# A change to a kernel

A Trainium2 kernel in raw Bass. Each change is traced through the code before it is run; then its result is given, and at the end why.

## The inputs

From the reference program:

~~~python
D_MODEL = 1024
BATCH = 1
SEQ = 512
DEPTH = 2
CHUNK = 64
N_META = 16
ROPE_THETA = 500000.0
ROPE_FRACTION = 4
NORM_EPS = 1e-6
HGRN_HEADS = 4
HGRN_HEAD_DIM = 128
HGRN_WIDTH = HGRN_HEADS * HGRN_HEAD_DIM
ATT_HEADS = 8
ATT_KV_HEADS = 2
ATT_HEAD_DIM = 64
ATT_GROUP = ATT_HEADS // ATT_KV_HEADS
ATT_WIDTH = ATT_HEADS * ATT_HEAD_DIM
ATT_KV_WIDTH = ATT_KV_HEADS * ATT_HEAD_DIM
IDX_HEADS = 8
IDX_HEAD_DIM = 32
TOPK_MAX = 256
Q_BLOCK = 128
N_BRANCHES = 2
N_GROUPS = 4
EXPERTS_PER_GROUP = 8
N_EXPERTS = N_GROUPS * EXPERTS_PER_GROUP
EXPERT_TOP_K = 2
EXPERT_FF = D_MODEL // 4
IN_SPLITS = (HGRN_WIDTH, HGRN_WIDTH, HGRN_WIDTH, HGRN_WIDTH,
             ATT_WIDTH, ATT_KV_WIDTH, ATT_KV_WIDTH,
             IDX_HEADS * IDX_HEAD_DIM, IDX_HEAD_DIM, IDX_HEADS,
             D_MODEL, D_MODEL)
IN_WIDTH = sum(IN_SPLITS)
kernel_name = "hybrid_hgrn2_dsa_hiermoe_streaming"
_drawn_inputs = setup_inputs
def setup_inputs(seed: int = 0) -> dict:
    key = jax.random.key(seed)
    ks = jax.random.split(key, 20)
    f32 = jnp.float32
    nrm = lambda k, shape, s: jax.random.normal(k, shape, f32) * s
    D = D_MODEL
    return {
        "x": nrm(ks[0], (BATCH, SEQ, D), 1.0),
        "meta_tokens": nrm(ks[1], (N_META, D), 1.0),
        "mix_norm_g": 1.0 + nrm(ks[2], (DEPTH, D), 0.02),
        "w_in": nrm(ks[3], (DEPTH, D, IN_WIDTH), D ** -0.5),
        "hgrn_lb_logits": nrm(ks[4], (DEPTH, HGRN_WIDTH), 0.5),
        "hgrn_norm_g": 1.0 + nrm(ks[5], (DEPTH, HGRN_WIDTH), 0.02),
        "idx_k_norm_g": 1.0 + nrm(ks[6], (DEPTH, IDX_HEAD_DIM), 0.02),
        "w_branch_hgrn": nrm(ks[7], (DEPTH, HGRN_WIDTH, D), HGRN_WIDTH ** -0.5),
        "w_branch_dsa": nrm(ks[8], (DEPTH, ATT_WIDTH, D), ATT_WIDTH ** -0.5),
        "w_out": nrm(ks[9], (DEPTH, D, D), D ** -0.5),
        "ffn_norm_g": 1.0 + nrm(ks[10], (DEPTH, D), 0.02),
        "router_group_w": nrm(ks[11], (DEPTH, D, N_GROUPS), D ** -0.5),
        "router_group_b": nrm(ks[12], (DEPTH, N_GROUPS), 0.01),
        "router_expert_w": nrm(ks[13], (DEPTH, D, N_EXPERTS), D ** -0.5),
        "router_expert_b": nrm(ks[14], (DEPTH, N_EXPERTS), 0.01),
        "w_expert_gate": nrm(ks[15], (DEPTH, N_EXPERTS, D, EXPERT_FF), D ** -0.5),
        "w_expert_up": nrm(ks[16], (DEPTH, N_EXPERTS, D, EXPERT_FF), D ** -0.5),
        "w_expert_down": nrm(ks[17], (DEPTH, N_EXPERTS, EXPERT_FF, D), EXPERT_FF ** -0.5),
        "final_norm_g": 1.0 + nrm(ks[18], (D,), 0.02),
    }
def setup_inputs(seed=0):
    import zlib
    import numpy as np
    out = dict(_drawn_inputs(seed))
    spreads = {}
    factors = {}
    for name, (base, spread) in spreads.items():
        noise = np.random.default_rng([zlib.crc32(name.encode()), seed]).standard_normal(out[name].shape)
        drawn = base * np.exp(spread * noise) if base else spread * noise
        out[name] = __import__('jax').numpy.asarray(drawn.astype(out[name].dtype))
    for name, factor in factors.items():
        out[name] = (out[name] * factor).astype(out[name].dtype)
    return out
~~~

## The kernel

This version passes the check below. Parts that the changes do not touch are left out, as marked.

~~~python
from contextlib import ExitStack
import concourse.bass as bass
from concourse import mybir
import numpy as np
F32 = mybir.dt.float32
F32R = mybir.dt.float32r
I32 = mybir.dt.int32
U8 = mybir.dt.uint8
ALU = mybir.AluOpType
ACT = mybir.ActivationFunctionType
AX = mybir.AxisListType.X
P = 128
D = 1024
KC = D // P
SEQ, NMETA = 512, 16
LT = SEQ + NMETA
# ... lines 17 to 25 stand in the diff
IH, ID = 8, 32
NG, EPG = 4, 8
NE = NG * EPG
FF = D // 4
SLOTS = 64
# ... lines 31 to 33 left out
REPL, HIDDEN, SENT, NEG = -3e38, -2e38, 3e38, -1e30
SCALAR_MIN = -3e38
INITS = 10
C_HQ, C_HF, C_HI, C_HG, C_AQ, C_AK, C_IK, C_GA, C_GB = 0, 512, 1024, 1536, 2048, 2560, 3072, 3112, 4136
# ... lines 38 to 46 left out
LEVELS = 8
# ... lines 48 to 54 left out
    jobs, last = [], {}
# ... lines 56 to 63 left out
        last[c] = add(*[(c, i) for i in range(NT)])
    add(*[(n, i) for i in range(NT) for n in ("it", "at")])
    for c in ("hf", "hq"):
        last[c] = add(*[(c, j) for j in range(HH)])
# ... lines 68 to 97 left out
    add(("rank",), ("slot",))
    return {j: n for n, j in enumerate(jobs)}, last
# ... lines 100 to 106 stand in the diff
    qb_ready=HH, kw_ready=HH, sq_ready=HH, ya_ready=1, mx_ready=40, p_ready=40, pn_ready=40, pt_used=20, mg_ready=8,
# ... lines 108 to 128 left out
def shape_constants():
# ... lines 130 to 139 left out
    lv = np.zeros((P, LEVELS, P), np.float32)
    lv[:, 0] = s == t
    for l in range(1, LEVELS):
        half = 2 ** (l - 1)
        lv[:, l] = (s // (2 * half) == t // (2 * half)) & (s % (2 * half) < half) & (t % (2 * half) >= half)
    cols = [
        np.eye(P), np.ones((P, P)), (s < t),
        rope(AD), rope(ID),
        np.broadcast_to(np.arange(64.0), (P, 64)), np.broadcast_to(np.arange(NBLK, dtype=float), (P, NBLK)),
        np.broadcast_to(np.arange(NE, dtype=float), (P, NE)),
# ... lines 150 to 158 stand in the diff
def program(nc, a, out):
    _, sizes, _ = shape_constants()
    with ExitStack() as ctx:
# ... lines 162 to 167 left out
        sem = {n: ctx.enter_context(nc.semaphore(n)) for n in PER}
# ... lines 169 to 174 left out
        r1 = sb("r1", [P, 3 * 2560])
        pr = sb("pr", [P, 4224])
        r2 = sb("r2", [P, 3168 + 1584 + 2560])
        AT = sb("AT", [P, HH, NT, P])
        sc = sb("sc", [P, NT, 4 + LT])
        vA = sb("vA", [P, NT, 2 * AD])
        S0 = sb("S", [P, HH, HD])
        ptb = sb("ptb", [P, 2, 1024])
        consts = sb("tables", [P, sum(sizes)])
# ... lines 184 to 190 stand in the diff
        yov = r1[:, 2048:3072]
        yg = r1[:, 0:4096].rearrange("p (u n) -> p u n", u=4)
        xT = r1[:, 4096:5120].rearrange("p (u c s) -> p u c s", u=2, c=KC)
# ... lines 194 to 196 left out
        am = r1[:, 7168:7296].rearrange("p (j s) -> p j s", j=2)
        xn = pr[:, 0:2048].rearrange("p (u n) -> p u n", u=2)
        kdup = pr[:, 0:1280].rearrange("p (i g r d) -> p i g r d", i=NT, g=2, r=2)
# ... lines 200 to 207 stand in the diff
        ixT = r2[:, 3168:4752].rearrange("p (c t) -> p c t", c=3)
# ... lines 209 to 221 left out
        S = [S0, ptb[:, 1, 0:HH * HD].rearrange("p (h e) -> p h e", h=HH)]
        ptq = ptb[:, :, :].rearrange("p a (b n) -> p (a b) n", b=2)
        at_ = [0]
# ... lines 225 to 232 stand in the diff
        def tiny(n):
# ... lines 234 to 240 left out
        lb, lb1, omlb, llb = tiny(HH), tiny(HH), tiny(HH), tiny(HH)
        dec = tiny(HH * NT).rearrange("p (h j) -> p h j", h=HH)
# ... lines 243 to 245 left out
        eps_t = tiny(1)
# ... lines 247 to 286 left out
        xh = rounded("x_high", "xnT", 0, KC * LT).rearrange("p (c t) -> p c t", c=KC)
        xl = rounded("x_low", "resid", 0, KC * LT).rearrange("p (c t) -> p c t", c=KC)
        yh = rounded("y_dsa_high", "r1", 0, 4 * LT).rearrange("p (c t) -> p c t", c=4)
# ... lines 290 to 295 stand in the diff
            return [x[:, 0:nk * nn].rearrange("p (c n) -> p c n", c=nk) for x in (gu_ring[:, slot, :], high, gu_low[slot])]
        def quarter(name, q):
            n = {"k3": 40, "wb": 2 * P}.get(name, P)
# ... lines 299 to 303 left out
            return slab(3)[:, u * 512:u * 512 + FF].rearrange("p (j s) -> p j s", j=2)
# ... lines 305 to 312 stand in the diff
        def bc(ap, axis, n):
            ap = ap.unsqueeze(axis)
# ... lines 315 to 322 stand in the diff
        @block.sync
        def _(sp):
# ... lines 325 to 331 left out
            with sp.Fori(0, DEPTH) as L:
# ... lines 333 to 337 left out
                def load_chunk(n, name):
# ... lines 339 to 349 left out
                    elif name[:2] == "wo":
                        c0 = 512 * int(name[2])
# ... lines 352 to 354 left out
                    else:
                        c0, nn = {"k3": (C_IK, 40), "k2": (C_AK, 512), "k1": (C_AQ, 512), "hi": (C_HI, 512),
# ... lines 357 to 409 left out
        def _(pe):
            mm, tr = nc.tensor.matmul, nc.tensor.transpose
            pe.wait_ge(sem["const_load"], 48)
            pe.wait_ge(sem["init"], INITS)
            with pe.Fori(0, DEPTH) as L:
                def at(name, k):
                    return sem[name], L * PER[name] + (START.get(name, 0) + k)
                def take(job):
                    n = JOBS[job]
                    pe.wait_ge(*at(f"free{n % 4}", n // 4))
                    return job_slab(job)
# ... lines 421 to 426 left out
                def norm_transposes(job, k0, then=None):
                    for i in range(NT):
# ... lines 429 to 435 left out
                        last.then_inc(sem["pe_done"], 1)
                def low_parts(name, q):
                    pe.wait_ge(*at("part_low", UNITS[name, q] + 1))
                def token_major(name, n, x_low, job):
                    low_parts(name, 3)
                    _, wh, wl = parts(name)
                    for i in range(NT):
                        s = take((*job, i))
                        settle(pe)
                        for c in range(KC):
                            for k, (x, w) in enumerate(((xh, wh), (xh, wl), (x_low, wh))):
                                last = mm(s[0:TS[i], 0:n], x[:, c, T0[i]:T0[i] + TS[i]], w[:, c, :],
                                          start=c == 0 and k == 0, stop=c == KC - 1 and k == 2)
                        last.then_inc(sem["pe_done"], 1)
# ... lines 450 to 456 stand in the diff
                def project(name, key, j0, n):
                    _, wh, wl = parts(name)
                    for j in range(n):
# ... lines 460 to 468 left out
                        last.then_inc(sem["pe_done"], 1)
# ... lines 470 to 479 left out
                last.then_inc(sem["pe_done"], 1)
# ... lines 481 to 483 left out
                for i in range(NT):
# ... lines 485 to 490 left out
                    tr(s[:, 256:256 + n], ikdup[0:n, i, :, :].rearrange("p r d -> p (r d)"), idn).then_inc(sem["pe_done"], 1)
# ... lines 492 to 497 left out
                    last.then_inc(sem["pe_done"], 1)
# ... lines 499 to 502 left out
                def index_scores(i, hd):
# ... lines 504 to 510 stand in the diff
                def level(hd, l):
                    s = take(("lv", hd, l))
# ... lines 513 to 522 stand in the diff
                freed(("hq", HH - 1))
                pe.wait_ge(*at("f_done", HH))
# ... lines 525 to 530 left out
                freed(("lv", HH - 1, LEVELS - 1))
                def update(j):
                    n = TS[j]
# ... lines 534 to 540 stand in the diff
                    freed(("kt", j))
                    for hd in range(HH):
                        last = mm(s[:, hd * P:(hd + 1) * P], kwT[0:n, j % 2, hd * P:(hd + 1) * P],
                                  vH[0:n, j, hd * P:(hd + 1) * P], start=True, stop=True)
                    last.then_inc(sem["pe_done"], 1)
                def output(j):
# ... lines 547 to 550 left out
                        freed(("su", j - 1))
# ... lines 552 to 558 stand in the diff
                    update(j)
                    if j > 0:
                        output(j - 1)
                output(NT - 2)
# ... lines 563 to 580 stand in the diff
                        if TS[i] <= 64:
# ... lines 582 to 591 stand in the diff
                kts = 0
                for n_, (i, g) in enumerate(groups):
# ... lines 594 to 597 left out
                    for k in range(i + 1):
# ... lines 599 to 603 left out
                        last.then_inc(sem["pe_done"], 1)
# ... lines 605 to 614 left out
                    last.then_inc(sem["pe_done"], 1)
# ... lines 616 to 630 left out
                    last.then_inc(sem["pe_done"], 1)
# ... lines 632 to 640 left out
                    last.then_inc(sem["pe_done"], 1)
# ... lines 642 to 651 left out
                last.then_inc(sem["pe_done"], 1)
# ... lines 653 to 656 left out
                last.then_inc(sem["pe_done"], 1)
# ... lines 658 to 743 left out
        def _(dve):
            V = nc.vector
            tt, ts, stt = V.tensor_tensor, V.tensor_scalar, V.scalar_tensor_tensor
# ... lines 747 to 761 left out
            with dve.Fori(0, DEPTH) as L:
# ... lines 763 to 765 left out
                def chained(ins):
                    n_[0] += 1
                    ins.then_inc(sem["dve"], 1)
                    return n_[0]
                def after(n):
                    dve.wait_ge(*at("dve", n))
                def link(ins):
                    after(chained(ins))
                def done(job):
                    dve.wait_ge(*at("pe_done", JOBS[job] + 1))
                def free(job):
                    return sem[f"free{JOBS[job] % 4}"], 1
                def freed(job):
                    dve.wait_ge(*at(f"free{JOBS[job] % 4}", JOBS[job] // 4 + 1))
                def norm_rows(k0, then=None):
# ... lines 781 to 783 left out
                    for i in range(NT):
# ... lines 785 to 789 left out
                        stt(xn[0:n, i % 2, :], h[0:n, i, :], rstd[0:n, i:i + 1], gB[0:n, :], ALU.mult, ALU.mult).then_inc(
                            sem["xn_ready"], 1)
# ... lines 792 to 798 stand in the diff
                for i in range(NT):
                    dve.wait_ge(*at("xh_ready", i + 1))
                    cols = slice(T0[i], T0[i] + TS[i])
                    tt(xl[:, :, cols], job_slab(("xt", i)).rearrange("p (c t) -> p c t", c=KC)[:, :, 0:TS[i]],
                       xh[:, :, cols].bitcast(F32), ALU.subtract).then_inc(*free(("xt", i)))
                dve.wait_ge(*at("par_load", 48))
                link(ts(llb, lb, 1e-18, None, ALU.max))
                ts(omlb, lb, -1.0, 1.0, ALU.mult, ALU.add).then_inc(sem["lb_ready"], 1)
# ... lines 807 to 836 left out
                link(tt(ik, ik, bc(ik_g, 1, NT), ALU.mult))
                rope(qtok[:, :, 768:1056].rearrange("p i (h d) -> p i h d", d=ID), 9, rope_i, 4)
# ... lines 839 to 855 stand in the diff
                    link(tt(l2, l2, l1, ALU.subtract))
                    n1 = chained(stt(l2, l2, 40.0, ov, ALU.add, ALU.subtract))
# ... lines 858 to 871 stand in the diff
                        gate_in(j + 1)
                    gate_out(j)
                def index_score(i, hd):
# ... lines 875 to 880 left out
                        dve.wait_ge(*at("rel_used", m))
# ... lines 882 to 888 stand in the diff
                    hd, l = m // 7, m % 7 + 1
# ... lines 890 to 898 stand in the diff
                    done(("lv", hd, l))
# ... lines 900 to 908 stand in the diff
                differences(0)
# ... lines 910 to 920 left out
                for hd in range(HH):
                    if hd >= 2:
# ... lines 923 to 934 stand in the diff
                    for n in range(2):
                        index_score(NT - 1, 2 * hd + n)
                dve.wait_ge(*at("ex_ready", 37))
                for j in range(NT - 1):
                    done(("ot", j - 1) if j > 1 else ("su", j))
                    s = job_slab(("su", j))
                    if j == 0:
                        V.tensor_copy(S0[:, :, :].rearrange("p h e -> p (h e)"), s[:, 0:512]).then_inc(*free(("su", j)))
                    else:
                        freed(("su", j - 1))
                        for hd in range(HH):
                            last = stt(S[j % 2][:, hd, :], S[(j - 1) % 2][:, hd, :], dec[:, hd, j:j + 1], s[:, hd * P:(hd + 1) * P], ALU.mult, ALU.add)
                        last.then_inc(*free(("su", j)))
# ... lines 948 to 954 stand in the diff
                        if hd == HH - 1:
                            last.then_inc(sem["ya_ready"], 1)
                def gated(c):
                    freed(("ga", c))
                    done(("wa", c))
                    tt(sga[:, c, :], wide(("wa", c)), sga[:, c, :], ALU.mult).then_inc(*free(("wa", c)))
                prev, rounds = {}, (TOPK + 4) // 8
                for r in range(rounds):
# ... lines 963 to 973 left out
                    for i in range(1, NT):
# ... lines 975 to 977 left out
                        prev[i] = chained(V.match_replace(s_, top8[0:TS[i], i - 1, :], s_, REPL))
                for i in range(1, NT):
# ... lines 980 to 986 stand in the diff
                    freed(("wa", c))
                settle(dve)
                def score_max(m):
# ... lines 990 to 993 left out
                    V.tensor_tensor_reduce(out=pb[0:n, hd, 0:W[i]], in0=wide(("qk", i, hd))[0:n, 0:W[i]], in1=sc[0:n, i, 4:4 + W[i]],
                                           scale=1.0, scalar=SCALAR_MIN, op0=ALU.add, op1=ALU.max,
                                           accum_out=mx[0:n, hd:hd + 1]).then_inc(*free(("qk", i, hd)))
                    freed(("qk", i, hd))
                    ts(nmx[0:n, hd:hd + 1], mx[0:n, hd:hd + 1], -AD ** -0.5, None, ALU.mult).then_inc(sem["mx_ready"], 1)
                def normalise(m):
# ... lines 1000 to 1003 left out
                    ts(pb[0:n, hd, 0:W[i]], pb[0:n, hd, 0:W[i]], pinv[0:n, hd:hd + 1], None, ALU.mult).then_inc(sem["pn_ready"], 1)
# ... lines 1005 to 1086 left out
                r_, e_, o_ = (x.rearrange("p a i -> p (a i)") for x in (rsel, esel, osel))
# ... lines 1088 to 1152 left out
        def _(act):
# ... lines 1154 to 1157 left out
            with act.Fori(0, DEPTH) as L:
# ... lines 1159 to 1161 left out
                def link(ins):
                    n_[0] += 1
                    ins.then_inc(sem["act"], 1)
                    act.wait_ge(*at("act", n_[0]))
                def done(job):
                    act.wait_ge(*at("pe_done", JOBS[job] + 1))
                def free(job):
                    return sem[f"free{JOBS[job] % 4}"], 1
                def freed(job):
                    act.wait_ge(*at(f"free{JOBS[job] % 4}", JOBS[job] // 4 + 1))
                def row_rms(weight):
                    act.dma_start(gB, a[weight][bass.ds(L, 1), :].broadcast_to([P, D])).then_inc(sem["g_load"], 16)
                    for i in range(NT):
# ... lines 1175 to 1178 left out
                            act.wait_ge(*at("cb_done", 2 * (i + 1) - 2 * NT))
# ... lines 1180 to 1188 stand in the diff
                    if (name, q) in HIGH_AFTER:
# ... lines 1190 to 1192 left out
                    cols = quarter(name, q)
                    A(high[:, :, cols], w[:, :, cols], ACT.Copy).then_inc(sem["part_high"], 1)
                act.wait_ge(*at("d_done", 0))
                act.dma_start(ik_g, a["idx_k_norm_g"][bass.ds(L, 1), :].broadcast_to([P, ID])).then_inc(sem["par_load"], 16)
                act.dma_start(rb, a["router_b"][bass.ds(L, 1), :].broadcast_to([P, 36])).then_inc(sem["par_load"], 16)
# ... lines 1198 to 1201 left out
                for i in range(NT):
                    done(("xt", i))
                    A(xh[:, :, T0[i]:T0[i] + TS[i]], job_slab(("xt", i)).rearrange("p (c t) -> p c t", c=KC)[:, :, 0:TS[i]],
                      ACT.Copy).then_inc(sem["xh_ready"], 1)
                act.wait_ge(*at("lb_ready", 1))
                A(llb, llb, ACT.Ln).then_inc(sem["lb_ln"], 1)
                for name, c0, n in (("k3", 1024, 40), ("k2", 512, 512), ("k1", 0, 512), ("hi", None, 512)):
# ... lines 1209 to 1215 left out
                    for i in range(NT if name != "k3" else 0):
                        done((name, i))
                        dst = vH[0:TS[i], i, :] if name == "hi" else qtok[0:TS[i], i, c0:c0 + n]
# ... lines 1219 to 1227 left out
                for i in range(NT):
                    done(("it", i))
                    A(ixT[:, :, T0[i]:T0[i] + TS[i]], job_slab(("it", i))[:, 0:384].rearrange("p (c t) -> p c t", c=3)[:, :, 0:TS[i]],
                      ACT.Copy).then_inc(*free(("it", i)))
                    done(("at", i))
                    A(aqk[:, :, T0[i]:T0[i] + TS[i]], job_slab(("at", i))[:, 0:768].rearrange("p (c t) -> p c t", c=6)[:, :, 0:TS[i]],
                      ACT.Copy).then_inc(*free(("at", i)))
                fb = pr[:, :].rearrange("p (k u t) -> p k u t", k=4, u=2)
                for j in range(HH):
                    e, l1, l2 = fb[:, 0, j % 2, :], fb[:, 2, j % 2, :], fb[:, 3, j % 2, :]
                    act.wait_ge(*at("e_ready", j + 1))
                    link(A(e, e, ACT.Exp))
                    A(l1, e, ACT.Ln, bias=one_t)
                    A(l2, e, ACT.Ln, bias=one_t, scale=lb[:, j:j + 1]).then_inc(sem["lnf_ready"], 1)
# ... lines 1242 to 1251 stand in the diff
                    if m >= 2:
                        act.wait_ge(*at("rel_used", m - 1))
# ... lines 1254 to 1260 stand in the diff
                level_exp(1)
                for kind, a_, b_ in mixed_jobs():
# ... lines 1263 to 1269 left out
                for hd in range(HH):
# ... lines 1271 to 1282 stand in the diff
                    A(kwT[0:n, j % 2, :], job_slab(("kt", j))[0:n, 0:512], ACT.Copy).then_inc(*free(("kt", j)))
                state_rows(0)
                for j in range(NT):
                    if j + 1 < NT - 1:
# ... lines 1287 to 1304 stand in the diff
                    done(("ga", c))
                    A(sga[:, c, :], wide(("ga", c)), ACT.Sigmoid).then_inc(*free(("ga", c)))
# ... lines 1307 to 1401 left out
                with act.If(n_over > 0):
                    with act.Fori(0, XBLK) as x:
# ... lines 1404 to 1406 left out
                        A(xgT.rearrange("p c s -> p (c s)"), slab(0)[:, 0:512], ACT.Copy).then_inc(sem["ov_xt"], 1)
                        act.wait_ge(*ov("ov_g"))
                        A(sg[:, 0, :], slab(1)[:, 0:128], ACT.Silu).then_inc(sem["ov_si"], 1)
                        act.wait_ge(*ov("ov_d"))
                        A(yov[0:SLOTS, :], slab(2)[0:SLOTS, :], ACT.Copy).then_inc(sem["ov_y"], 1)
                        act.wait_ge(*ov("ov_y"))
                        act.dma_start(yrow[bass.ds((x + NE) * SLOTS, SLOTS), :], yov[0:SLOTS, :]).then_inc(sem["ov_yd"], 16)
# ... lines 1414 to 1419 left out
            act.dma_start(gB, a["final_norm_g"].broadcast_to([P, D])).then_inc(sem["fin_g"], 16)
            for i in range(NT):
                n = TS[i]
                act.wait_ge(sem["cb_done"], (DEPTH - 1) * PER["cb_done"] + START["cb_done"] + 2 * (i + 1))
# ... lines 1424 to 1434 stand in the diff
            for r in (pr[:, :], ptb[:, :, :], AT[:, :, :, :], vA[:, :, :], S0[:, :, :]):
                G.memset(r, 0.0).then_inc(sem["init"], 1)
            pool.wait_ge(sem["init"], INITS - 1)
            G.memset(eps_t, EPS).then_inc(sem["init"], 1)
            pool.wait_ge(sem["x_load"], 16 * len(xslices))
            with pool.Fori(0, DEPTH) as L:
                def at(name, k):
                    return sem[name], L * PER[name] + (START.get(name, 0) + k)
                def low_part(name, q):
                    pool.wait_ge(*at("part_high", UNITS[name, q] + 1))
                    w, high, low = parts(name)
                    cols = quarter(name, q)
                    G.tensor_tensor(low[:, :, cols], w[:, :, cols], high[:, :, cols].bitcast(F32), ALU.subtract).then_inc(
                        sem["part_low"], 1)
                for i in range(NT):
                    pool.wait_ge(*at("cb_done", 2 * (i + 1) - 2 * NT))
                    settle(pool)
                    pool.dma_start(hrow[T0[i]:T0[i] + TS[i], :], h[0:TS[i], i, :]).then_inc(sem["h_out"], 16)
                for name in SPLIT[:SPLIT.index("hg")]:
                    for q in range(1 if name == "k3" else 4):
                        low_part(name, q)
# ... lines 1456 to 1462 stand in the diff
                with pool.If(L < 1):
                    for n in range(XBLK * SLOTS // (2 * P)):
# ... lines 1465 to 1467 left out
                pool.wait_ge(*at(*freed_at(("hq", HH - 1))))
                for m in range(HH * 7):
                    hd, l, u = m // 7, m % 7 + 1, m % 2
                    half = 2 ** (l - 1)
# ... lines 1472 to 1487 stand in the diff
                        if name == "wb":
                            pool.wait_ge(*at("yh_ready", q + 1))
                            G.tensor_tensor(yl[:, q, :], ybT[:, q, :], yh[:, q, :].bitcast(F32), ALU.subtract).then_inc(sem["yl_ready"], 1)
# ... lines 1491 to 1495 left out
                for e in range(NE):
                    pool.wait_ge(*at("t_done", e - 1))
                    settle(pool)
                    pool.indirect_dma_start(xg[0:SLOTS, e % 2, :], None, xrow, bass.IndirectOffsetOnAxis(ap=idx[:, e:e + 1], axis=0)).then_inc(
# ... lines 1500 to 1540 left out
def kernel(x, meta_tokens, mix_norm_g, w_in, hgrn_lb_logits, hgrn_norm_g, idx_k_norm_g, w_branch_hgrn,
# ... lines 1542 to 1545 left out
    consts, _, lvm = shape_constants()
# ... lines 1547 to 1563 left out
~~~

## The check

Each version is built for the chip and then run in the instruction-level simulator with its race detector on. The run must end, and the outputs must be finite and agree with the reference within bounds. A version can fail by a data race, a semaphore race, a deadlock, NaN or inf, wrong values, a read of memory that it has not written, or a refusal by the build. The simulator fills memory that was never written with NaN and refuses most reads of bytes that still belong to an earlier tile. The race detector takes semaphore waits and drains, with what follows from them, as order. Queue order serves between TensorE's matmuls and transposes, except in the row-tile case below; on another engine it does not order a compute instruction's write after an earlier compute instruction's read, whatever the distance. It also counts as data races, when nothing orders them, two engines on one PSUM bank and 32-partition quadrant, reads included; two matmuls from different row tiles of one tiling mode into one bank and quadrant; and two Pool instructions in which different Q7 cores both read or both write the same 16 partitions, the cores being counted from each operand's start partition. A wait on an engine's compute instruction covers its earlier compute instructions. Most reads of SBUF or PSUM bytes last written under another tensor's name are refused, padding included.

## Change 1, to the kernel above

~~~diff
--- before.py
+++ after.py
@@ -17,9 +17,9 @@
 DEPTH = 2
 EPS = 1e-6
 NT = 5
-T0 = [0, 80, 208, 336, 464]
-TS = [80, 128, 128, 128, 64]
-W = [80, 208, 336, 464, 528]
+T0 = [0, 16, 144, 272, 400]
+TS = [16, 128, 128, 128, 128]
+W = [16, 144, 272, 400, 528]
 TOPK = min(256, LT // 4)
 HH, HD = 4, 128
 AH, AD = 8, 64
@@ -100,7 +100,7 @@
 JOBS, LAST = plan_jobs()
 NJ = len(JOBS)
 PER_SLAB = [len([n for n in JOBS.values() if n % 4 == s]) for s in range(4)]
-DVE_OPS, ACT_OPS = 273, 14
+DVE_OPS, ACT_OPS = 277, 14
 PER = dict(
     pe_done=NJ, dve=DVE_OPS, act=ACT_OPS, ss_ready=0, rms_ready=2, xn_ready=2 * NT, ksq_ready=1,
     kn_ready=1, rope_ready=1, e_ready=HH, lnf_ready=HH, f_done=HH, rel_used=32, d_ready=32, ex_ready=37, qe_ready=28,
@@ -150,9 +150,7 @@
         np.broadcast_to(np.arange(NG, 0, -1.0), (P, NG)), np.broadcast_to(np.arange(EPG, 0, -1.0), (P, EPG)),
         np.broadcast_to(SLOTS * np.arange(1.0, KMAX + 1), (P, KMAX)),
         np.arange(P)[:, None] + np.array(T0)[None, :],
-        np.broadcast_to((np.arange(NT * P) % P != 0), (P, NT * P)),
-        np.where((s < NMETA) & (np.arange(W[0])[None] >= NMETA), NEG, 0.0),
-        np.arange(P)[:, None] % SLOTS == np.arange(SLOTS)[None],
+        np.broadcast_to(~np.isin(np.arange(LT), T0), (P, LT)),
     ]
     sizes = [c.shape[1] for c in cols]
     return np.concatenate([np.asarray(c, np.float32) for c in cols], 1), sizes, lv.reshape(P, -1)
@@ -184,7 +182,7 @@
         lvm = sb("masks_u8", [P, LEVELS, P], U8)
         small = sb("small", [P, 1300])
         qtok = r1[:, 0:NT * 1064].rearrange("p (i n) -> p i n", i=NT)
-        hq, hk, hb = (r1[:, n * 2560:(n + 1) * 2560].rearrange("p (h j t) -> p h j t", h=HH, j=NT) for n in range(3))
+        hq, hk, hb = (r1[:, n * 2560:n * 2560 + HH * LT].rearrange("p (h t) -> p h t", h=HH) for n in range(3))
         sga = r1[:, 2560:2560 + 8 * LT].rearrange("p (c t) -> p c t", c=8)
         xg = r1[:, 0:2048].rearrange("p (u n) -> p u n", u=2)
         ysb = r1[:, 2048:3072].rearrange("p (u n) -> p u n", u=2)
@@ -200,8 +198,8 @@
         ikdup = pr[:, 1280:1920].rearrange("p (i r d) -> p i r d", i=NT, r=4)
         k3f = pr[:, 2048:2048 + LT]
         rt = pr[:, 1920:4224]
-        ebuf, qe, ke = (pr[:, n * 1280:(n + 1) * 1280].rearrange("p (u t) -> p u t", u=2) for n in range(3))
-        osq = pr[:, 0:2560].rearrange("p (h t) -> p h t", h=HH)
+        ebuf, qe, ke = (pr[:, n * 2 * LT:(n + 1) * 2 * LT].rearrange("p (u t) -> p u t", u=2) for n in range(3))
+        osq = pr[:, 0:HH * LT].rearrange("p (h t) -> p h t", h=HH)
         pb = pr[:, :].rearrange("p (h t) -> p h t", h=8)
         sgb = pb
         aqk = r2[:, 0:3168].rearrange("p (c t) -> p c t", c=6)
@@ -225,8 +223,8 @@
         def const(n):
             at_[0] += sizes[n]
             return consts[:, at_[0] - sizes[n]:at_[0]]
-        ident, ones, tri, rope_a, rope_i, io64, ioblk, ioe, descg, desce, kthr, tokid, reset, mask0, fold = (
-            const(n) for n in range(15))
+        ident, ones, tri, rope_a, rope_i, io64, ioblk, ioe, descg, desce, kthr, tokid, reset = (
+            const(n) for n in range(13))
         rope_a = rope_a.rearrange("p (a i d) -> p a i d", a=2, i=NT)
         rope_i = rope_i.rearrange("p (a i d) -> p a i d", a=2, i=NT)
         at_[0] = 0
@@ -290,6 +288,8 @@
         yl = rounded("y_dsa_low", "r2", 4752, 4 * LT).rearrange("p (c t) -> p c t", c=4)
         ml = rounded("merged_low", "r1", 2560, KC * LT).rearrange("p (c t) -> p c t", c=KC)
         high_a, high_b = rounded("chunk_high_a", "dn_ring", 0, 4096), rounded("chunk_high_b", "r2", 0, 4416)
+        def first_tile(l):
+            return int(2 ** l > TS[0])
         def parts(name):
             slot, nk, nn = CHUNKS.index(name) % 2, 4 if name == "wb" else KC, {"k3": 40, "wb": 1024}.get(name, 512)
             high = {"k3": high_b[:, 4096:], "k1": high_b, "wb": high_b, "wo1": high_b}.get(name, high_a)
@@ -305,8 +305,10 @@
         def job_slab(job):
             return slab(JOBS[job])
         def wide(job):
-            first = 512 - (LT // 2 if job[0] in ("k3", "hf", "hq", "hg", "ga", "gb", "wb") else 80)
+            first = 512 - LT // 2 if job[0] not in ("ix", "qk") or W[job[1]] == LT else 0
             return job_slab(job)[:, first:first + LT]
+        def spans(n):
+            return ((0, n),) if n <= 512 else ((0, n // 2), (n // 2, n))
         xrow = nc.dram_tensor("xrow", (LT, D), F32, kind="Internal").ap()
         hrow = nc.dram_tensor("hrow", (LT, D), F32, kind="Internal").ap()
         yrow = nc.dram_tensor("yrow", (NBLK * SLOTS, D), F32, kind="Internal").ap()
@@ -315,8 +317,7 @@
             shape = list(ap.shape)
             shape[axis] = n
             return ap.broadcast_to(shape)
-        xslices = [(0, 0, NMETA, "meta", 0), (0, NMETA, 64, "x", 0)] + [
-            (i, 0, TS[i], "x", T0[i] - NMETA) for i in range(1, NT)]
+        xslices = [(0, 0, NMETA, "meta", 0)] + [(i, 0, TS[i], "x", T0[i] - NMETA) for i in range(1, NT)]
         block = ctx.enter_context(nc.Block())
         def settle(eng):
             eng.sem_inc(sem["settled"], 1)
@@ -450,7 +451,7 @@
                 def feature_major(job, lhs, rhs, nk):
                     take(job)
                     o = wide(job)
-                    for lo, hi in ((0, 80), (80, LT)):
+                    for lo, hi in spans(LT):
                         for c in range(nk):
                             last = mm(o[:, lo:hi], lhs(c), rhs(c, lo, hi), start=c == 0, stop=c == nk - 1)
                     last.then_inc(sem["pe_done"], 1)
@@ -504,7 +505,7 @@
                     take(("ix", i, hd))
                     o = wide(("ix", i, hd))
                     r = 32 * (hd % 4)
-                    for lo, hi in ((0, 80), (80, W[i])):
+                    for lo, hi in spans(W[i]):
                         last = mm(o[0:TS[i], lo:hi], ixT[r:r + 32, hd // 4, T0[i]:T0[i] + TS[i]], ixT[r:r + 32, 2, lo:hi],
                                   start=True, stop=True, tile_position=(r, 0))
                     last.then_inc(sem["pe_done"], 1)
@@ -513,10 +514,10 @@
                     if l > 0:
                         pe.wait_ge(*at("qe_ready", hd * 7 + l))
                     u = (hd * 7 + l - 1) % 2
-                    for j in range(NT):
-                        k_, q_ = (hk[:, hd, j, :], hq[:, hd, j, :]) if l == 0 else (
-                            ke[:, u, j * P:(j + 1) * P], qe[:, u, j * P:(j + 1) * P])
-                        last = mm(s[:, j * P:(j + 1) * P], k_, q_, start=True, stop=True)
+                    for j in range(first_tile(l), NT):
+                        n, t = TS[j], slice(T0[j], T0[j] + TS[j])
+                        k_, q_ = (hk[:, hd, t], hq[:, hd, t]) if l == 0 else (ke[:, u, t], qe[:, u, t])
+                        last = mm(s[0:n, j * P:j * P + n], k_, q_, start=True, stop=True)
                     last.then_inc(sem["pe_done"], 1)
                 for hd in range(IH):
                     index_scores(1, hd)
@@ -534,7 +535,7 @@
                     s = take(("kt", j))
                     settle(pe)
                     for hd in range(HH):
-                        last = tr(s[0:n, hd * P:(hd + 1) * P], hk[:, hd, j, 0:n], ident[:, :])
+                        last = tr(s[0:n, hd * P:(hd + 1) * P], hk[:, hd, T0[j]:T0[j] + n], ident[:, :])
                     last.then_inc(sem["pe_done"], 1)
                     s = take(("su", j))
                     settle(pe)
@@ -552,7 +553,7 @@
                     for hd in range(HH):
                         o = s[:, hd * P:hd * P + n]
                         if j > 0:
-                            mm(o, S[(j - 1) % 2][:, hd, :], hq[:, hd, j, 0:n], start=True, stop=False)
+                            mm(o, S[(j - 1) % 2][:, hd, :], hq[:, hd, T0[j]:T0[j] + n], start=True, stop=False)
                         last = mm(o, vH[0:n, j, hd * P:(hd + 1) * P], AT[0:n, hd, j, 0:n], start=j == 0, stop=True)
                     last.then_inc(sem["pe_done"], 1)
                 for j in range(NT - 1):
@@ -563,18 +564,19 @@
                 output(NT - 1)
                 project("hg", "hg", 0, 4)
                 for hd in range(HH):
-                    s = take(("on", hd))
+                    take(("on", hd))
+                    o = wide(("on", hd))
                     pe.wait_ge(*at("sq_ready", hd + 1))
-                    mm(s[:, 0:512], ones[:, :], osq[:, hd, 0:512], start=True, stop=True)
-                    mm(s[:, 512:640], ones[:, :], osq[:, hd, 512:640], start=True, stop=True).then_inc(sem["pe_done"], 1)
+                    for lo, hi in spans(LT):
+                        last = mm(o[:, lo:hi], ones[:, :], osq[:, hd, lo:hi], start=True, stop=True)
+                    last.then_inc(sem["pe_done"], 1)
                 project("ga0", "ga", 0, 4)
                 project("ga1", "ga", 4, 4)
                 w = chunk("wa").rearrange("p (c n) -> p c n", c=4)
                 pe.wait_ge(*at("ya_ready", 1))
-                yflat = [hq[:, k, :, :].rearrange("p j t -> p (j t)") for k in range(HH)]
                 for c in range(8):
                     feature_major(("wa", c), lambda k: w[:, k, c * P:(c + 1) * P],
-                                  lambda k, lo, hi: yflat[k][:, 0:80] if lo == 0 else yflat[k][:, P:P + LT - 80], HH)
+                                  lambda k, lo, hi: hq[:, k, lo:hi], HH)
                 def scores(i, g):
                     for hd in range(4 * g, 4 * g + 4):
                         take(("qk", i, hd))
@@ -582,10 +584,9 @@
                             settle(pe)
                         o = wide(("qk", i, hd))
                         r = 64 * (hd % 2)
-                        for lo, hi in ((0, 80), (80, W[i])):
-                            if lo < hi:
-                                last = mm(o[0:TS[i], lo:hi], aqk[r:r + 64, hd // 2, T0[i]:T0[i] + TS[i]],
-                                          aqk[r:r + 64, 4 + g, lo:hi], start=True, stop=True, tile_position=(r, 0))
+                        for lo, hi in spans(W[i]):
+                            last = mm(o[0:TS[i], lo:hi], aqk[r:r + 64, hd // 2, T0[i]:T0[i] + TS[i]],
+                                      aqk[r:r + 64, 4 + g, lo:hi], start=True, stop=True, tile_position=(r, 0))
                         last.then_inc(sem["pe_done"], 1)
                 scores(0, 0)
                 groups = [(i, g) for i in range(NT) for g in range(2)]
@@ -792,7 +793,7 @@
                         if then and i >= 2:
                             then(i - 2)
                 norm_rows(0)
-                V.tensor_copy(sc[:, 0, 4:4 + W[0]], mask0)
+                V.memset(sc[:, 0, 4:4 + W[0]], 0.0)
                 dve.wait_ge(*at("xn_ready", NT))
                 dve.wait_ge(*at("h_out", 16 * NT))
                 settle(dve)
@@ -839,17 +840,11 @@
                 V.tensor_copy(ikdup[:, :, :, :], bc(ik, 2, 4)).then_inc(sem["rope_ready"], 1)
                 fb = pr[:, :].rearrange("p (k u t) -> p k u t", k=4, u=2)
                 done(("at", NT - 1))
-                pads = r1[:, :].rearrange("p (a j t) -> p a j t", a=3 * HH, j=NT)
-                V.memset(pads[:, :, 0, TS[0]:], 0.0)
-                link(V.memset(pads[:, :, NT - 1, TS[NT - 1]:], 0.0))
                 def gate_in(j):
                     done(("hf", j))
                     z = wide(("hf", j))
                     ts(fb[:, 0, j % 2, :], z, -1.0, 40.0, ALU.mult, ALU.min).then_inc(sem["e_ready"], 1)
                     ts(fb[:, 1, j % 2, :], z, -1.0, 40.0, ALU.mult, ALU.max).then_inc(*free(("hf", j)))
-                def padded(dst, j):
-                    flat = dst[:, j, :, :].rearrange("p j t -> p (j t)")
-                    return (flat[:, 0:80], slice(0, 80)), (flat[:, P:P + LT - 80], slice(80, LT))
                 def gate_out(j):
                     e, ov, l1, l2 = (fb[:, k, j % 2, :] for k in range(4))
                     dve.wait_ge(*at("lnf_ready", j + 1))
@@ -858,14 +853,11 @@
                     n2 = chained(V.tensor_scalar_add(l1, e, 1.0))
                     after(n2)
                     n2 = chained(V.reciprocal(l1, l1))
-                    for dst, cols in padded(hb, j):
-                        ts(dst, l2[:, cols], llb[:, j:j + 1], None, ALU.max)
+                    chained(ts(hb[:, j, :], l2, llb[:, j:j + 1], None, ALU.max))
                     after(n2)
-                    for dst, cols in padded(hk, j):
-                        last = stt(dst, e[:, cols], omlb[:, j:j + 1], l1[:, cols], ALU.mult, ALU.mult)
-                    link(last)
-                    flat = hb[:, j, :, :].rearrange("p j t -> p (j t)")
-                    V.tensor_tensor_scan(flat, reset, flat, 0.0, ALU.mult, ALU.add).then_inc(sem["f_done"], 1)
+                    n2 = chained(stt(hk[:, j, :], e, omlb[:, j:j + 1], l1, ALU.mult, ALU.mult))
+                    after(n2)
+                    V.tensor_tensor_scan(hb[:, j, :], reset, hb[:, j, :], 0.0, ALU.mult, ALU.add).then_inc(sem["f_done"], 1)
                 gate_in(0)
                 for j in range(HH):
                     if j + 1 < HH:
@@ -882,7 +874,7 @@
                     acc, r_, w_ = sc[0:n, i, 4:4 + W[i]], rel[0:n, m % 2, 0:W[i]], iw[0:n, i, hd:hd + 1]
                     (ts(acc, r_, w_, None, ALU.mult) if hd == 0 else stt(acc, r_, w_, acc, ALU.mult, ALU.add)).then_inc(
                         sem["rel_used"], 1)
-                    if hd == IH - 1 and i < NT - 1:
+                    if hd == IH - 1:
                         dve.wait_ge(*at("rel_used", i * IH))
                         V.memset(sc[0:64, i, 4 + W[i] - 64:4 + W[i]], HIDDEN)
                 def differences(m):
@@ -890,9 +882,10 @@
                     half = 2 ** (l - 1)
                     if m >= 2:
                         dve.wait_ge(*at("qe_ready", m - 1))
-                    b = hb[:, hd, :, :].rearrange("p j t -> p (j t)").rearrange("p (n a t) -> p n a t", a=2, t=half)
-                    e = ebuf[:, m % 2, :].rearrange("p (n a t) -> p n a t", a=2, t=half)
-                    mid = b[:, :, 0, half - 1:half].broadcast_to([P, 640 // (2 * half), half])
+                    t0 = T0[first_tile(l)]
+                    b = hb[:, hd, t0:].rearrange("p (n a t) -> p n a t", a=2, t=half)
+                    e = ebuf[:, m % 2, t0:].rearrange("p (n a t) -> p n a t", a=2, t=half)
+                    mid = b[:, :, 0, half - 1:half].broadcast_to([P, (LT - t0) // (2 * half), half])
                     tt(e[:, :, 1, :], b[:, :, 1, :], mid, ALU.subtract)
                     tt(e[:, :, 0, :], mid, b[:, :, 0, :], ALU.subtract).then_inc(sem["d_ready"], 1)
                 def take_level(hd, l):
@@ -900,9 +893,12 @@
                     if l > 0:
                         freed(("lv", hd, l - 1))
                     settle(dve)
-                    V.copy_predicated(AT[:, hd, :, :], bc(lvm[:, l, :], 1, NT),
-                                      job_slab(("lv", hd, l))[:, 0:640].rearrange("p (j t) -> p j t", j=NT)).then_inc(
-                                          *free(("lv", hd, l)))
+                    s = job_slab(("lv", hd, l))
+                    n = TS[0]
+                    if first_tile(l) == 0:
+                        V.copy_predicated(AT[0:n, hd, 0, 0:n], lvm[0:n, l, 0:n], s[0:n, 0:n])
+                    V.copy_predicated(AT[:, hd, 1:, :], bc(lvm[:, l, :], 1, NT - 1),
+                                      s[:, P:NT * P].rearrange("p (j t) -> p j t", t=P)).then_inc(*free(("lv", hd, l)))
                 dve.wait_ge(*at("f_done", HH))
                 dve.wait_ge(*at("at_clear", 1))
                 dve.wait_ge(sem["y_init"], 16 * XBLK * SLOTS // (2 * P))
@@ -923,12 +919,12 @@
                         dve.wait_ge(*at("kw_ready", hd - 1))
                     else:
                         dve.wait_ge(*at("qe_ready", 27 + hd))
-                    b = hb[:, hd, :, :]
-                    tt(ebuf[:, hd % 2, :].rearrange("p (j t) -> p j t", j=NT), b[:, :, P - 1:P].broadcast_to([P, NT, P]), b,
-                       ALU.subtract).then_inc(sem["d_ready"], 1)
+                    n = TS[0]
+                    tt(ebuf[:, hd % 2, 0:n], hb[:, hd, n - 1:n].broadcast_to([P, n]), hb[:, hd, 0:n], ALU.subtract)
+                    b, e = (x.rearrange("p (j t) -> p j t", t=P) for x in (hb[:, hd, n:], ebuf[:, hd % 2, n:]))
+                    tt(e, b[:, :, P - 1:P].broadcast_to([P, NT - 1, P]), b, ALU.subtract).then_inc(sem["d_ready"], 1)
                     dve.wait_ge(*at("ex_ready", 28 + 2 * hd + 1))
-                    q_ = hq[:, hd, :, :].rearrange("p j t -> p (j t)")
-                    k_ = hk[:, hd, :, :].rearrange("p j t -> p (j t)")
+                    q_, k_ = hq[:, hd, :], hk[:, hd, :]
                     tt(q_, q_, qe[:, hd % 2, :], ALU.mult).then_inc(sem["qb_ready"], 1)
                     dve.wait_ge(*at("ex_ready", 28 + 2 * hd + 2))
                     tt(k_, k_, ebuf[:, hd % 2, :], ALU.mult).then_inc(sem["kw_ready"], 1)
@@ -948,7 +944,7 @@
                 def hgrn_output():
                     for hd in range(HH):
                         freed(("on", hd))
-                        q_, k_, b_ = (r[:, hd, :, :].rearrange("p j t -> p (j t)") for r in (hq, hk, hb))
+                        q_, k_, b_ = (r[:, hd, :] for r in (hq, hk, hb))
                         link(V.reciprocal(b_, b_))
                         link(stt(q_, q_, hn_g[:, hd:hd + 1], b_, ALU.mult, ALU.mult))
                         last = tt(q_, q_, k_, ALU.mult)
@@ -980,7 +976,12 @@
                     after(prev[i])
                     s_ = sc[0:TS[i], i, 4:4 + W[i]]
                     prev[i] = chained(ts(s_, s_, 0.5 * (REPL + HIDDEN), NEG, ALU.is_gt, ALU.mult))
-                after(prev[NT - 1])
+                    if W[i] - 64 < TOPK:
+                        after(prev[i])
+                        V.memset(sc[0:64, i, 4:4 + W[i] - 64], 0.0)
+                        prev[i] = chained(V.memset(sc[0:64, i, 4 + W[i] - 64:4 + W[i]], NEG))
+                for i in range(1, NT):
+                    after(prev[i])
                 for c in range(2, 8):
                     gated(c)
                 for c in range(4, 8):
@@ -1180,9 +1181,6 @@
                         n = TS[i]
                         link(A(pr[0:n, 2048:3072], h[0:n, i, :], ACT.Square, accum_out=ss[0:n, i:i + 1]))
                     A(rms, ss, ACT.Sqrt, scale=1.0 / D, bias=eps_t).then_inc(sem["rms_ready"], 1)
-                def padded(dst, j):
-                    flat = dst[:, j, :, :].rearrange("p j t -> p (j t)")
-                    return (flat[:, 0:80], slice(0, 80)), (flat[:, P:P + LT - 80], slice(80, LT))
                 def high_part(name, q):
                     n = CHUNKS.index(name)
                     act.wait_ge(*at(f"gu{n % 2}", 16 * (n // 2 + 1)))
@@ -1242,10 +1240,7 @@
                     high_part("hq", j)
                 for j in range(HH):
                     done(("hq", j))
-                    o = wide(("hq", j))
-                    (d0, c0), (d1, c1) = padded(hq, j)
-                    A(d0, o[:, c0], ACT.Copy)
-                    A(d1, o[:, c1], ACT.Copy).then_inc(*free(("hq", j)))
+                    A(hq[:, j, :], wide(("hq", j)), ACT.Copy).then_inc(*free(("hq", j)))
                 def relu(i, hd):
                     m = (i - 1) * IH + hd
                     done(("ix", i, hd))
@@ -1254,7 +1249,8 @@
                     A(rel[0:TS[i], m % 2, 0:W[i]], wide(("ix", i, hd))[0:TS[i], 0:W[i]], ACT.Relu).then_inc(*free(("ix", i, hd)))
                 def level_exp(m):
                     act.wait_ge(*at("d_ready", m + 1))
-                    A(ebuf[:, m % 2, :], ebuf[:, m % 2, :], ACT.Exp).then_inc(sem["ex_ready"], 1)
+                    e = ebuf[:, m % 2, T0[first_tile(m % 7 + 1)]:]
+                    A(e, e, ACT.Exp).then_inc(sem["ex_ready"], 1)
                 for hd in range(IH):
                     relu(1, hd)
                 level_exp(0)
@@ -1271,12 +1267,13 @@
                     done(("lv", HH - 1, LEVELS - 1))
                     if hd >= 2:
                         act.wait_ge(*at("qb_ready", hd - 1))
-                    A(qe[:, hd % 2, :], hb[:, hd, :, :].rearrange("p j t -> p (j t)"), ACT.Exp).then_inc(sem["ex_ready"], 1)
+                    A(qe[:, hd % 2, :], hb[:, hd, :], ACT.Exp).then_inc(sem["ex_ready"], 1)
                     act.wait_ge(*at("d_ready", 28 + hd + 1))
                     A(ebuf[:, hd % 2, :], ebuf[:, hd % 2, :], ACT.Exp).then_inc(sem["ex_ready"], 1)
                     for n in range(2):
                         relu(NT - 1, 2 * hd + n)
-                A(dec, hb[:, :, :, P - 1], ACT.Exp).then_inc(sem["ex_ready"], 1)
+                A(dec[:, :, 1:], hb[:, :, T0[1]:].rearrange("p h (j t) -> p h j t", t=P)[:, :, :, P - 1], ACT.Exp).then_inc(
+                    sem["ex_ready"], 1)
                 def state_rows(j):
                     n = TS[j]
                     done(("kt", j))
@@ -1287,18 +1284,15 @@
                         state_rows(j + 1)
                     n = TS[j]
                     done(("ot", j))
-                    A(hq[:, :, j, 0:n], job_slab(("ot", j))[:, 0:512].rearrange("p (h t) -> p h t", h=HH)[:, :, 0:n], ACT.Copy).then_inc(
+                    A(hq[:, :, T0[j]:T0[j] + n], job_slab(("ot", j))[:, 0:512].rearrange("p (h t) -> p h t", h=HH)[:, :, 0:n], ACT.Copy).then_inc(
                         *free(("ot", j)))
                 for j in range(HH):
                     done(("hg", j))
-                    o = wide(("hg", j))
-                    (d0, c0), (d1, c1) = padded(hk, j)
-                    A(d0, o[:, c0], ACT.Silu)
-                    A(d1, o[:, c1], ACT.Silu).then_inc(*free(("hg", j)))
+                    A(hk[:, j, :], wide(("hg", j)), ACT.Silu).then_inc(*free(("hg", j)))
                     high_part("ga0", j)
                 for hd in range(HH):
                     done(("on", hd))
-                    A(hb[:, hd, :, :].rearrange("p j t -> p (j t)"), job_slab(("on", hd))[:, 0:640], ACT.Sqrt, scale=1.0 / HD, bias=eps_t).then_inc(
+                    A(hb[:, hd, :], wide(("on", hd)), ACT.Sqrt, scale=1.0 / HD, bias=eps_t).then_inc(
                         *free(("on", hd)))
                 act.wait_ge(*at("ya_ready", 1))
                 for c in range(8):
@@ -1424,11 +1418,10 @@
                 A(pr[0:n, 2048:3072], h[0:n, i, :], ACT.Square, accum_out=ss[0:n, i:i + 1]).then_inc(sem["fin_ss"], 1)
                 act.wait_ge(sem["fin_ss"], i + 1)
             A(rms, ss, ACT.Sqrt, scale=1.0 / D, bias=eps_t).then_inc(sem["fin_rms"], 1)
-            outs = [(0, NMETA, 64, 0)] + [(i, 0, TS[i], T0[i] - NMETA) for i in range(1, NT)]
-            for i, r, n, s0 in outs:
+            for i in range(1, NT):
                 act.wait_ge(sem["fin_y"], i + 1)
-                act.dma_start(out[s0:s0 + n, :], h[r:r + n, i, :]).then_inc(sem["out_done"], 16)
-            act.wait_ge(sem["out_done"], 16 * len(outs))
+                act.dma_start(out[T0[i] - NMETA:T0[i] - NMETA + TS[i], :], h[:, i, :]).then_inc(sem["out_done"], 16)
+            act.wait_ge(sem["out_done"], 16 * (NT - 1))
         @block.gpsimd
         def _(pool):
             G = nc.gpsimd
@@ -1456,7 +1449,7 @@
                     if name == "k2":
                         pool.wait_ge(*at("d_done", 0))
                         settle(pool)
-                        G.memset(r1[:, :], 0.0).then_inc(sem["r1_clear"], 1)
+                        G.memset(r1[:, 0:NT * 1064], 0.0).then_inc(sem["r1_clear"], 1)
                         G.memset(AT[:, :, :, :], 0.0).then_inc(sem["at_clear"], 1)
                 pool.wait_ge(*at("at_clear", 1))
                 settle(pool)
@@ -1472,16 +1465,15 @@
                     pool.wait_ge(*at("ex_ready", m + 1))
                     if m >= 2:
                         pool.wait_ge(*at("pe_done", JOBS[("lv", (m - 2) // 7, (m - 2) % 7 + 1)] + 1))
-                    q_, k_, e_, qo, ko = (x.rearrange("p (n a t) -> p n a t", a=2, t=half) for x in (
-                        hq[:, hd, :, :].rearrange("p j t -> p (j t)"), hk[:, hd, :, :].rearrange("p j t -> p (j t)"),
-                        ebuf[:, u, :], qe[:, u, :], ke[:, u, :]))
+                    q_, k_, e_, qo, ko = (x[:, T0[first_tile(l)]:].rearrange("p (n a t) -> p n a t", a=2, t=half) for x in (
+                        hq[:, hd, :], hk[:, hd, :], ebuf[:, u, :], qe[:, u, :], ke[:, u, :]))
                     G.tensor_tensor(qo[:, :, 1, :], q_[:, :, 1, :], e_[:, :, 1, :], ALU.mult)
                     G.tensor_tensor(ko[:, :, 0, :], k_[:, :, 0, :], e_[:, :, 0, :], ALU.mult).then_inc(sem["qe_ready"], 1)
                 for q in range(4):
                     low_part("hg", q)
                 for hd in range(HH):
                     pool.wait_ge(*at(*freed_at(("ot", NT - 1))))
-                    q_ = hq[:, hd, :, :].rearrange("p j t -> p (j t)")
+                    q_ = hq[:, hd, :]
                     G.tensor_tensor(osq[:, hd, :], q_, q_, ALU.mult).then_inc(sem["sq_ready"], 1)
                 for name in SPLIT[SPLIT.index("hg") + 1:]:
                     for q in range(4):
~~~

### Trace

1. Hunks in order.
- T0, TS and W: tiles become 16,128,128,128,128.
- DVE_OPS goes from 273 to 277.
- Constants: `reset` has LT columns; `mask0` and `fold` are dropped.
- hq/hk/hb lose their padding (528 a head in r1); ebuf/qe/ke/osq in pr shrink alike.
- `first_tile`, `wide` and `spans` place PSUM jobs.
- xslices and the output DMAs follow the tiles.
- PE: feature_major, ix, lv, kt, ot, on, wa, qk.
- DVE: tile 0 mask, gates, HIDDEN memset, differences, take_level, last decays, HGRN output, selection tail.
- ACT: copies without `padded`, dec, exp.
- Pool: shorter r1 clear, level products, squares.

2. Shapes. 16+4*128 = 528 = LT. T0 is the running sum 0,16,144,272,400 and W its ends. xslices: meta in rows 0:16 of tile 0, then x from T0[i]-16 = 0,128,256,384. The printed wait uses `len(xslices)`. Outputs cover 512 rows and `16 * (NT - 1)` = 64 matches four DMAs. Closed.

3. Constants. Columns: eye, ones, tri, two ropes, io64, ioblk, ioe, two descending rows, kthr, tokid, reset = 13, and `range(13)` unpacks 13. Could `fold` still be read? No printed line reads it; a hidden one cannot be judged. `reset` is zero at 0,16,144,272,400 and one elsewhere, so the scan `state = reset*state + hb` restarts at each tile.

4. PSUM spans. `spans(528)` gives (0,264),(264,528). `wide` starts at 248, so the first span ends at slab column 512, a bank edge, and the second ends at 776. For ix and qk with W of 16,144,272,400 the start is 0 and one span fits bank 0; at W = 528 the start is 248 again. Writer and reader both call `wide` with the same job. The "on" sums now use `wide` at both ends. No matmul crosses a bank, and none exceeds 512 columns.

5. lv matmuls. j=0 writes `s[0:16, 0:16]`; j=1..4 write 128 columns at 128,256,384,512. `first_tile(l)` is 1 from 2^5=32. The consumer reads `s[0:n, 0:n]` only while it is 0, then `s[:, P:NT*P]`. Each byte read is written in the same job. M=16 with K=128 keeps all rows, so no second row tile appears.

6. Level arithmetic. l=1: half 1, 528/2 = 264 pairs. l=4: block 16, 33 blocks, the first being tile 0 and the rest aligned, because 16 is a multiple of 16. l=5: t0=16, 512/32 = 16 blocks. l=7: 512/128 = 4. DVE, ACT (`T0[first_tile(m % 7 + 1)]`) and Pool take the same slice. The mask at tile 0 is `lvm[0:16, l, 0:16]`, whose levels 0..4 cover a 16-square triangle. Closed.

7. Unwritten halves. Pool writes only a=1 of qe and a=0 of ke, while PE reads all. Who wrote the others? qe is pr[1056:2112], the `ov` plane of fb; ke is pr[2112:3168], the `l1` plane; both filled on all partitions over 528 columns by the gates. Finite, about 40 and at most 1, under the same tensor pr; entries made from them are masked by the predicate.

8. DVE count. The pads `link` goes: -1. gate_out had four counted operations in the affected stretch (n1, n2, reciprocal, hk link) and now has five, as hb is chained: +4 over four heads. The tail adds one chained memset where `W[i] - 64 < TOPK`: TOPK = 132, values 80, 208, 336, 464, so only i=1: +1. Total +4 = 277. The loop base `L * PER` therefore stays exact.

9. gate_out order. hb write is chained, hk write chained, then `after(n2)` waits the later; it covers hb, so the in-place scan reads finished bytes. `after(n2)` before hk covers the reciprocal. gate_in(2) overwrites fb[0,0] read by hk of head 0, already awaited. hb reuses qtok bytes 5120:5320; `done(("at", NT - 1))` stays before it, and PE had waited for rope_ready, which covers DVE's earlier reads.

10. r1 clear. Now 0:5320 = NT*1064, exactly qtok. In the second layer r1 carries bytes of "merged_low" up to 2560+4224 = 6784. Are 5320:6784 read as r1 before being written? hk ends at 4672; hb is 5120:7232, each head fully written by `ts(hb[:, j, :], ...)` before its scan. The gaps at 2112:2560 and 4672:5120 are addressed by no new view. sga is written per chunk. Closed by that `ts`.

11. Last decays. DVE writes ebuf[0:16] and ebuf[16:528] disjointly; the second increment covers both before ACT's whole Exp. The wait before reuse is qe_ready 27 and 28, then kw_ready; Pool's last reads are covered. dec[:, :, 1:] takes hb columns 143, 271, 399, 527 for j=1..4; the state loop reads dec only for j=1..3, and tile 0 copies directly. ex_ready still gets 28+8+1 = 37.

12. Selection. HIDDEN is now set in tile 4 too, after `rel_used` 32, which covers the accumulate. Is the memset ordered before the first max? A DVE wait `freed(("su", 0))` follows on an increment issued after the memset, so it covers it. With 17 rounds, tile 1 rows 0:64 hold 80 visible and 64 hidden keys; hidden ones would be picked. The tail rewrites those rows to 0 and NEG after `after(prev[i])`, and `after` over all i follows. Rows 64:128 pick from 144. From tile 2 on, 208 visible exceed 132, so no hidden key is picked; an unpicked HIDDEN, -2e38, is above -2.5e38 and becomes NEG.

13. Tile 0 masking. Its 16 meta rows see 16 meta columns, zero added: the old mask gave the same for rows below 16. Tile 1's first 64 rows see 80 keys, as old tile 0 did.

14. Mixed contraction sizes. K=16 now meets K=128 in attention sums over key tiles. These start at row 0 and are different tile heights, not two row tiles of one mode. Output of tile 4 formerly mixed K=128 and K=64 in one bank and is now uniform. qk tile 0 has M=16 with row positions 0 and 64; `if TS[i] <= 64` brings `settle(pe)` there, and alternate heads use separate slabs. Whether a 64-row by 16-column matmul is accepted, the Trainium skill does not contradict: row and column groups are 32-aligned and compose.

15. HGRN output. ACT writes hq tile columns after `done(("ot", j))`; all 528 are covered, Pool squares them into pr[0:2112], and ebuf and qe users are finished by the ot chain. `wa` reads `hq[:, k, lo:hi]` after ya_ready. The partition starts of new operands are all 0.

16. Weighing. No fault was reached. The hidden routing with only 16 valid rows in tile 0 remains unseen. The riskiest new access is reading hb past the shortened clear, closed by `chained(ts(hb[:, j, :], l2, ...))` and its `after`. The forecast is a pass.

Verdict before the run: it passes the check (chance of passing: 82 in 100).

### Result

The version passed the check. It also gave the right result on a Trainium2 chip.

## Why change 1 passed

A near version failed with a data race:

~~~text
RaceCondition: Single-core race (core 0)
WRITE(pr) without proper synchronization with prior op READ(pr) which is DVE instruction #56, but this WRITE is only synchronized with DVE instructions through #55.
Prior Instruction I-5449 : DVE TensorScalarPtr wait:S[dve]>=R[DVE_tmp_5446] out=[dt.float32@r1_set+2560:[[7680, 128], [1, 528]]] in=[dt.float32@pr_set:[[4224, 128], [1, 528]], dt.float32@small_set+109:[[1300, 128], [1, 1]], dt.float32@pr_set+2112:[[4224, 128], [1, 528]]] op0=AluOpType.mult reverse0=False op1=AluOpType.mult reverse1=False apply_transpose=False is_tensor_scalar_addr=False is_scalar_tensor_tensor=True is_tensor_tensor_scan=False negate_second_output=False 
[cut]
~~~

From that version to this one:

~~~diff
--- before.py
+++ after.py
@@ -101,5 +101,5 @@
 NJ = len(JOBS)
 PER_SLAB = [len([n for n in JOBS.values() if n % 4 == s]) for s in range(4)]
-DVE_OPS, ACT_OPS = 273, 14
+DVE_OPS, ACT_OPS = 277, 14
 PER = dict(
     pe_done=NJ, dve=DVE_OPS, act=ACT_OPS, ss_ready=0, rms_ready=2, xn_ready=2 * NT, ksq_ready=1,
@@ -854,8 +854,8 @@
                     after(n2)
                     n2 = chained(V.reciprocal(l1, l1))
-                    n1 = chained(ts(hb[:, j, :], l2, llb[:, j:j + 1], None, ALU.max))
+                    chained(ts(hb[:, j, :], l2, llb[:, j:j + 1], None, ALU.max))
                     after(n2)
-                    stt(hk[:, j, :], e, omlb[:, j:j + 1], l1, ALU.mult, ALU.mult)
-                    after(n1)
+                    n2 = chained(stt(hk[:, j, :], e, omlb[:, j:j + 1], l1, ALU.mult, ALU.mult))
+                    after(n2)
                     V.tensor_tensor_scan(hb[:, j, :], reset, hb[:, j, :], 0.0, ALU.mult, ALU.add).then_inc(sem["f_done"], 1)
                 gate_in(0)
~~~

The place most likely to break is the read of `e` and `l1` by the `hk` operation in `gate_out`. For head 0, `e` is `pr` columns 0:528. At loop trip j=1, `gate_in(2)` writes `fb[:, 0, 0, :]`, the same columns, on the same engine. By the stated check, queue order on an engine other than TensorE does not order a compute instruction's write after an earlier compute instruction's read, so a wait or an explicit drain must.

The passing version counts the operation, `n2 = chained(stt(hk[:, j, :], ...))`, and waits with `after(n2)`, which also covers the earlier `hb` write before the scan. The code before change 1 had `link(last)` there.

The near version left the `stt` uncounted and waited only `after(n1)`, which ends at the `hb` write. Its message fits: the reader writes `r1_set+2560` (`hk`, head 0) and reads `pr_set` at 0 and +2112 (`e`, `l1`). The WRITE is synchronized only through #55, and the read is #56. The writer is cut off; likely it is `gate_in(2)`.

One counted operation more in each of four heads gives `DVE_OPS` 273 + 4 = 277. The rule comes from the stated check; the message shows its use. The near version on a chip: not run.

The trace in hindsight. Step 9 decided it: "gate_in(2) overwrites fb[0,0] read by hk of head 0, already awaited" is the pair that the near version's message most likely shows. Step 8's count holds: -1 for the pads, +4 for the gates, +1 for the tail memset, 273 + 4 = 277. Step 16 ranked another access, `hb` beyond the shortened clear, as riskiest, yet it cites the same stretch and its `after`. Step 14 on contraction sizes and separate slabs, step 9 on `rope_ready`, and the routing doubt in step 16 rested on left-out lines. The simulator pass settles these for the check, and the chip run gave the right result.

To carry over. When a padded multi-part write on VectorE is merged into one instruction, check that the last reader of a double-buffered plane is still counted and awaited before the next trip overwrites that plane, and that the per-iteration operation count follows.
